# A change to a kernel

A Trainium2 kernel in raw Bass. Each change is traced through the code before it is run; then its result is given, and at the end why.

## The inputs

From the reference program:

~~~python
D_MODEL = 2048
BATCH = 1
SEQ = 256
DEPTH = 1
GRID_W = 64
CTX_LEN = 256
N_MIXERS = 3
N_LAYERS_A = (DEPTH + 2) // N_MIXERS
N_LAYERS_B = (DEPTH + 1) // N_MIXERS
N_LAYERS_C = DEPTH // N_MIXERS
NORM_EPS = 1e-6
ROPE_THETA = 10000.0
SSM_D_INNER = 2 * D_MODEL
SSM_HEAD_DIM = 64
SSM_HEADS = SSM_D_INNER // SSM_HEAD_DIM
SSM_STATE = 128
SSM_GROUPS = 8
SSM_CONV = 3
SSM_CHUNK = 128
SSM_CONV_DIM = SSM_D_INNER + 2 * SSM_GROUPS * SSM_STATE
SSM_IN_DIM = SSM_D_INNER + SSM_CONV_DIM + 2 * SSM_HEADS
HEAD_DIM = 128
WIN_HEADS = D_MODEL // HEAD_DIM
WIN_KV_HEADS = 4
WINDOW = 128
BLOCK = 128
DIFF_HEADS = D_MODEL // (2 * HEAD_DIM)
MOE_GROUPS = 4
MOE_EXPERTS_PER_GROUP = 8
MOE_EXPERTS = MOE_GROUPS * MOE_EXPERTS_PER_GROUP
MOE_TOP_K = 2
MOE_D_FF = D_MODEL // 4
MOE_BLOCK = 128
F32 = jnp.float32
kernel_name = "hybrid_ssd_swa_diffattn_hmoe_dit"
~~~

The reference program's inputs, by name, type and shape:

~~~text
x: float32 [1, 256, 2048]
c: float32 [1, 2048]
ctx: float32 [1, 256, 2048]
c_ctx: float32 [2048]
ada_w: float32 [1, 2048, 12288]
ada_b: float32 [1, 12288]
norm_g: float32 [1, 2, 2048]
ssm_w_in: float32 [1, 2048, 10368]
ssm_conv_w: float32 [1, 3, 6144]
ssm_conv_b: float32 [1, 6144]
ssm_a_log: float32 [1, 2, 64]
ssm_dt_bias: float32 [1, 2, 64]
ssm_d: float32 [1, 64]
ssm_norm_g: float32 [1, 4096]
ssm_w_out: float32 [1, 4096, 2048]
win_w_qkv: float32 [0, 2048, 3072]
win_q_g: float32 [0, 128]
win_k_g: float32 [0, 128]
win_sinks: float32 [0, 16]
win_w_out: float32 [0, 2048, 2048]
diff_w_qkv: float32 [0, 2048, 6144]
diff_q_g: float32 [0, 128]
diff_k_g: float32 [0, 128]
diff_lam: float32 [0, 4, 128]
diff_subln_g: float32 [0, 256]
diff_w_out: float32 [0, 2048, 2048]
moe_w_group: float32 [1, 2048, 4]
moe_b_group: float32 [1, 4]
moe_w_expert: float32 [1, 2048, 32]
moe_b_expert: float32 [1, 32]
moe_w_gate: float32 [1, 32, 2048, 512]
moe_w_up: float32 [1, 32, 2048, 512]
moe_w_down: float32 [1, 32, 512, 2048]
~~~

## The kernel

This version passes the check below. Parts that the changes do not touch are left out, as marked.

~~~python
from contextlib import ExitStack
import numpy as np
import concourse.bass as bass
from concourse import mybir
F32 = mybir.dt.float32
F32R = mybir.dt.float32r
I32 = mybir.dt.int32
U32 = mybir.dt.uint32
ALU = mybir.AluOpType
ACT = mybir.ActivationFunctionType
AX_X = mybir.AxisListType.X
P = 128
EPS = 1e-6
NEG = -1.0e30
CHUNKS = [("B", 0), ("C", 0), ("x", 0), ("z", 0), ("z", 1), ("x", 1), ("z", 2), ("z", 3), ("x", 2), ("x", 3)]
NCH = len(CHUNKS)
CONV_AT = {0: 0, 1: 1, 2: 2, 5: 3, 8: 4, 9: 5}
TURN_AT = {0: 0, 2: 1, 5: 2, 8: 3, 9: 4}
NCONV, NTURN = len(CONV_AT), len(TURN_AT)
TURN_BEFORE = {0: -1, 2: 1, 5: 0, 8: 2, 9: 3}
NADA = 8
ADA_STEP = {0: 0, 1: 1, 2: 2, 3: 3, 5: 4, 6: 5, 7: 6, 8: 7}
LOADS = [("w", 0)] + [t for n in range(NCH - 1) for t in [("w", n + 1)] + ([("a", ADA_STEP[n])] if n in ADA_STEP else [])]
RAW = 3
SLOTS = 64
def build(nc, t):
    D = t["x"].shape[2]
    L = t["x"].shape[1]
    LC = t["ctx"].shape[1]
    T = L + LC
    KC = D // P
    TT = L // P
    DI = t["ssm_norm_g"].shape[1]
    IC = DI // P
    HEADS = t["ssm_d"].shape[1]
    CD = t["ssm_conv_w"].shape[2]
    GN = (CD - DI) // 2
    GROUPS = GN // P
    R = HEADS // GROUPS
    GC = IC // GROUPS
# ... lines 41 to 45 left out
    ADA1 = 2 * KC
    ADA2 = 4 * KC
    NB1 = ADA1 // 4
    assert L == 256 and LC == 256 and R == 8 and GC == 4 and ADA2 == NADA * GROUPS and TT == 2
    FRONT = ADA1 + 1
    FSLOT = [0, 1, 2, 3, 4, 5, 6] * 2 + [7, 8, 3, 4, 5, 6, 7, 8, 3, 4, 5, 6, 7, 8, 4, 6, 7, 8, 4]
    FNTH = [FSLOT[:pos].count(FSLOT[pos]) for pos in range(len(FSLOT))]
    PRE = RAW * FSLOT.count(0)
    assert len(FSLOT) == FRONT and FSLOT.count(0) == FSLOT.count(1) == FSLOT.count(2)
    BLOCK_PAIRS = [(j, NB1 // 2 + j) for j in range(NB1 // 2)]
    A1_ORDER = [blk for pair in BLOCK_PAIRS for blk in pair]
    DT_POS = 4 * NB1 // 2
# ... lines 58 to 63 stand in the diff
    NQ = 4
    NT = 2 * NQ + FC
    WC = 3 * P
    w_in = t["ssm_w_in"][0].rearrange("(k p) n -> p k n", p=P)
# ... lines 68 to 74 stand in the diff
    Z0, X0, B0, C0, DT0 = 0, DI, 2 * DI, 2 * DI + GN, 2 * DI + 2 * GN
    def w_in_at(g, n):
        kind, c = CHUNKS[n]
        return {"z": Z0 + 512 * g + P * c, "x": X0 + 512 * g + P * c, "B": B0 + P * g, "C": C0 + P * g}[kind]
    def conv_col(g, n):
        kind, c = CHUNKS[n]
        return {"x": GC * g + c, "B": IC + g, "C": IC + GROUPS + g}[kind]
    with ExitStack() as ctx:
        def sb(name, shape, dt=F32):
            return ctx.enter_context(nc.sbuf_tensor(name, shape, dt))
        def sem(name):
            return ctx.enter_context(nc.semaphore(name))
        ident = sb("ident", [P, P])
        ones = sb("ones", [P, P])
# ... lines 89 to 93 left out
        adab = packs[:, 0, 0:96]
        g0col, g1col = packs[:, 1, 96:112], packs[:, 1, 112:128]
        ngcol = packs[:, 2, 96:128]
# ... lines 97 to 102 left out
        arow = sb("arow", [P, 512])
# ... lines 104 to 108 left out
        ssq = sb("ssq", [P, 8])
        rms = sb("rms", [P, 8])
        rstd = sb("rstd", [P, 8])
# ... lines 112 to 117 left out
        def at(name, kb, shape, dt=F32):
            size = int(np.prod(shape[1:])) * 4
            assert kb * KB + size <= ARENA, name
            return nc.alloc_sbuf_tensor_at(name, shape, dt, offset=base + int(kb * KB))
        hTh = at("hTh", 0, [P, KC, T], F32R)
        hTl = at("hTl", 32, [P, KC, T], F32R)
        raw = at("raw", 64, [P, RAW, D])
        whi = at("whi", 88, [P, 2, D], F32R)
        wlo = at("wlo", 104, [P, 2, D], F32R)
# ... lines 127 to 132 left out
        zs = at("zs", 164, [P, GC, L])
        dx = at("dx", 168, [P, GC, L])
        st = at("st", 172, [P, 2, 512])
        bT = at("bT", 176, [P, L])
        cT = at("cT", 177, [P, L])
# ... lines 138 to 147 stand in the diff
        prow = at("prow", 184, [P, 3, P])
        sqr0 = at("sqr0", 186, [P, D])
        dtw = at("dtw", 120, [P, 8, T])
# ... lines 151 to 168 stand in the diff
        iota_r = at("iota_r", 194, [P, RPAD])
        strict = at("strict", 193, [P, P])
        iota_e = at("iota_e", 51, [P, NE])
        rt = at("rt", 48, [P, TT, 11, NE])
        pick = at("pick", 186, [P, TT, 3, NE])
# ... lines 174 to 185 stand in the diff
        gsb = at("gsb", 28, [P, FF])
        gTb = at("gTb", 184, [P, L])
# ... lines 188 to 194 left out
        banks = [ctx.enter_context(nc.psum_tensor(f"bank{i}", [P, 512], F32)) for i in range(8)]
        TURN, CBK, STK = banks[3], banks[4], [banks[5], banks[4]]
# ... lines 197 to 203 stand in the diff
        s_x = [sem(f"s_xin{i}") for i in range(2)]
        s_fr = [sem(f"s_fr{i}") for i in range(6)]
        s_const = sem("s_const")
        s_raw = [sem(f"s_raw{i}") for i in range(RAW)]
        s_ptr = sem("s_ptr")
        s_cvec = sem("s_cvec")
        s_ssq = sem("s_ssq")
        s_mean = sem("s_mean")
# ... lines 212 to 217 left out
        s_ada = [sem(f"s_adaq{i}") for i in range(4)]
# ... lines 219 to 222 left out
        s_hi = sem("s_hi")
        s_lo = sem("s_lo")
        s_win = sem("s_win")
        s_wh = sem("s_wh")
        s_drain = sem("s_drain")
        s_cvA = sem("s_cvA")
        s_cvB = sem("s_cvB")
        s_th = sem("s_th")
        s_prod = sem("s_prod")
        s_T = sem("s_T")
        s_Tev = sem("s_Tev")
# ... lines 234 to 255 left out
        s_st = sem("s_st")
        s_stev = sem("s_stev")
# ... lines 258 to 263 stand in the diff
        s_azero = sem("s_azero")
        s_asum = sem("s_asum")
        s_adaev = sem("s_adaev")
        s_ads = sem("s_ads")
        s_yld = [sem(f"s_yld{i}") for i in range(GROUPS)]
# ... lines 269 to 283 stand in the diff
        s_h2 = sem("s_h2")
        s_h2h = sem("s_h2h")
# ... lines 286 to 299 left out
        s_iota = sem("s_iota")
# ... lines 301 to 323 left out
        def a_view(slot):
            return raw[:, slot, :].rearrange("p (k n) -> p k n", k=4)
# ... lines 326 to 333 left out
        def raw_of(pos):
            return pos % RAW
# ... lines 336 to 341 left out
        def _(sp):
            def front_load(pos):
                if pos == DT_POS:
                    src = w_in[:, :, DT0:DT0 + P]
                    dst = front_tile(pos).rearrange("p (k n) -> p k n", k=KC)
                else:
                    a = pos - (pos > DT_POS)
                    src = ada_tile(A1_ORDER[a // 4], a % 4)
                    dst = front_tile(pos).rearrange("p (k n) -> p k n", k=4)
# ... lines 351 to 369 left out
            def slot_free(g, pos, first):
# ... lines 371 to 377 left out
                if kind == "w":
                    sp.wait_ge(s_lo, NCH * bg + (n + 2))
                else:
                    for i in range(4):
                        sp.wait_ge(s_ada[i], NADA * bg + (ADA1 + n + 1))
            def group_loads(g, first=False):
                for pos, (kind, n) in enumerate(LOADS):
# ... lines 385 to 387 left out
                    if kind == "w" and CHUNKS[n] == ("z", 0):
                        src = w_in[:, :, bass.ds(g * 256 + g * 256, P)]
                    elif kind == "w":
                        src = w_in[:, :, bass.ds(w_in_at(g, n), P)]
                    else:
                        src = ada_tile(2 * g + (NB1 + n // 4), n % 4)
                    sp.dma_start(a_view(raw_of(pos)) if kind == "a" else w_view(raw, raw_of(pos)), src).then_inc(s_raw[raw_of(pos)], 16)
            group_loads(0, first=True)
            with sp.Fori(1, GROUPS) as g:
# ... lines 397 to 429 stand in the diff
                             src[e, :, QW * q:QW * q + QW, :].rearrange("o p c n -> (o p) c n")).then_inc(s_wt[j], 16)
# ... lines 431 to 437 stand in the diff
                if j == 6:
# ... lines 439 to 441 left out
                up_gate(slice(0, 1), j)
            sp.wait_ge(s_xg, KC)
            for f in range(FC):
                down(slice(0, 1), f)
# ... lines 446 to 459 left out
            for q in range(4 * TT):
                nb, tt = q % 4, q // 4
                sp.wait_ge(s_acc2, nblk * (4 * TT) + (4 + q + 1))
                sp.dma_start(t["out"][0, tt * P:(tt + 1) * P, nb * 512:nb * 512 + 512], x1[:, tt, nb * 512:nb * 512 + 512]).then_inc(s_out[q % 2], 16)
# ... lines 464 to 466 left out
        def _(pool):
            pool.memset(ident[:, :], 0.0).then_inc(s_const, 1)
            pool.memset(ones[:, :], 1.0).then_inc(s_const, 1)
# ... lines 470 to 476 left out
            pool.affine_select(out=tri_lo[:, :], in_=ones[:, :], compare_op=ALU.is_ge, fill=0.0, base=0,
# ... lines 478 to 480 left out
            for i in range(2):
                rows = slice(HEADS * i, HEADS * (i + 1))
                pool.dma_start(cum_d[rows, :], dtw[rows, 6, 0:L]).then_inc(s_yst[i], 16)
            for i in range(2):
                pool.wait_ge(s_yst[i], 16)
            def load_bc(s, hf):
                for d in range(2):
# ... lines 488 to 524 stand in the diff
                      allow_small_or_imprecise_dtypes=True).then_inc(s_iota, 1)
            pool.affine_select(out=strict[:, :], in_=ones[:, :], compare_op=ALU.is_gt, fill=0.0, base=0,
# ... lines 527 to 529 left out
        def _(act):
# ... lines 531 to 546 left out
            act.activation(cth[:, :, :], cvec[:, :, :], ACT.Tanh).then_inc(s_cvec, 1)
# ... lines 548 to 575 left out
            act.activation(whi[:, 0, :], front_tile(DT_POS), ACT.Copy).then_inc(s_hi, 1)
# ... lines 577 to 580 left out
            def conv_first(g, n):
                width = T if CHUNKS[n][0] in "Bx" else L
                act.wait_ge(s_win, NCH * g + (n + 2))
                if not (isinstance(g, int) and g == 0 and n < 2):
                    act.wait_ge(s_prod, NCH * g + (n - 1))
                col = conv_col(g, n)
                act.activation(cv[:, n % 2, 0:width], banks[(n + 1) % 2][:, 0:width], ACT.Identity,
                               scale=tapc[:, 1, bass.ds(col, 1)], bias=tapc[:, 3, bass.ds(col, 1)]).then_inc(s_cvA, 1)
# ... lines 589 to 591 left out
            act.activation(dtw[:, 1, :], dtw[:, 1, :], ACT.Exp, scale=-1.0).then_inc(s_dexp, 1)
# ... lines 593 to 597 left out
            act.activation(dtw[:, 3, :], dtw[:, 2, :], ACT.Ln).then_inc(s_dln, 1)
# ... lines 599 to 607 stand in the diff
                if n == 0:
                    act.activation(btok[:, :, :], TURN[:, 0:2 * P].rearrange("p (t n) -> p t n", t=2), ACT.Copy).then_inc(s_Tev, 1)
                else:
                    c = CHUNKS[n][1]
                    act.activation(xtok[:, :, P * c:P * c + P], TURN[:, :].rearrange("p (t n) -> p t n", t=4), ACT.Copy).then_inc(s_Tev, 1)
            def decays(s, hf):
# ... lines 614 to 617 left out
                if hf == 1:
                    for h in range(2):
                        act.wait_ge(s_y[h], GC * s + 2)
                act.activation(ce[:, :, :], bc[:, :, :], ACT.Exp).then_inc(s_ebc, 1)
            def steps(g, w, ssd):
                s = g - 1
                for n in range(NCH):
                    if w and n in (4, 9):
                        ada_row(g, n // 9)
                    if w and n + 1 < NCH and not (isinstance(g, int) and g == 0 and n < 2):
                        conv_hi(g, n + 1)
# ... lines 629 to 634 stand in the diff
                        tanh_of(g, n - 1)
                    if n == 0 and ssd:
                        tanh_of(s, NCH - 1)
                    if w and n in CONV_AT:
                        if not (isinstance(g, int) and g == 0 and n == 0):
                            conv_first(g, n)
                    if ssd and n == 0:
                        turn_store(s, 8)
                    if ssd and n == 1:
                        turn_store(s, 9)
                    if ssd and n == 2:
                        act.wait_ge(s_st, s + 1)
                        act.activation(st[:, 0, :], STK[0][:, :], ACT.Copy)
                        act.activation(st[:, 1, :], STK[1][:, :], ACT.Copy).then_inc(s_stev, 1)
                    if w and n in (2, 4, 7):
                        turn_store(g, {2: 0, 4: 2, 7: 5}[n])
            def ada_row(g, j):
                for i in range(4):
                    act.wait_ge(s_ada[i], NADA * g + (ADA1 + 4 * j + 4))
                if not (isinstance(g, int) and g == 0 and j == 0):
                    act.wait_ge(s_asum, 2 * g + j)
                act.activation(arow[:, :], ADAK[:, :], ACT.Copy).then_inc(s_adaev, 1)
            steps(0, True, False)
            with act.Fori(1, GROUPS - 1) as g:
# ... lines 659 to 677 stand in the diff
            act.activation(rms[:, 6:8], ssq[:, 4:6], ACT.Sqrt).then_inc(s_rms, 1)
            for k in range(1, KC, 2):
                act.wait_ge(s_h2t, k + 1)
                act.activation(h2T[:, k, :], banks[k % 2][:, 0:L], ACT.Copy).then_inc(s_h2tA, 1)
            for tt in range(TT):
                act.activation(h2h[:, tt, :], h2[:, tt, :], ACT.Copy).then_inc(s_h2h, 1)
# ... lines 684 to 690 left out
            for k in range(1, KC, 2):
                act.wait_ge(s_xg, k + 1)
                act.activation(xgT[:, k, 0:ROWS], banks[4 + k % 4][:, :], ACT.Copy).then_inc(s_xgA, 1)
            act.wait_ge(s_tab, 1)
            nblk = act.value_load(itab[0:1, 2 * P:2 * P + 1], min_val=2, max_val=P)
            def expert(b):
                for h in range(2):
                    act.wait_ge(s_gu[h], b * NQ + NQ)
                act.activation(gsb[:, :], banks[0][:, :], ACT.Copy).then_inc(s_gc, 1)
# ... lines 700 to 706 left out
        def _(dve):
# ... lines 708 to 757 left out
            def rest(k):
                dve.wait_ge(s_hh, k + 1)
                dve.tensor_tensor(hTl[:, k, :], xnT[:, k, :], hTh[:, k, :].bitcast(F32), ALU.subtract).then_inc(s_hl, 1)
# ... lines 761 to 766 left out
            def lo(m, slot, raw_tile, free=True):
                dve.wait_ge(s_hi, m + 1)
# ... lines 769 to 774 stand in the diff
            ada_rows(2)
# ... lines 776 to 778 left out
            conv_lo(0, 0)
# ... lines 780 to 783 left out
            dve.memset(ADAK[:, :], 0.0).then_inc(s_azero, 1)
            conv_lo(0, 1)
            def store(g, n):
                kind, c = CHUNKS[n]
                dve.wait_ge(s_th, NCH * g + (n + 1))
                if kind == "C":
                    if not (isinstance(g, int) and g == 0):
                        dve.wait_ge(s_cb, g)
                    dst, w = cT[:, :], L
# ... lines 793 to 803 stand in the diff
                    dve.wait_ge(s_prod, NCH * g + (n + 1))
                    dve.tensor_copy(bT[:, :], slx[:, n % 2, 0:L]).then_inc(s_bT, 1)
            def skip_term(g, n):
                c = CHUNKS[n][1]
                dve.wait_ge(s_prod, NCH * g + (n + 1))
                dve.tensor_scalar(dx[:, c, :], slx[:, n % 2, 0:L], dcol[:, bass.ds(GC * g + c, 1)], None, ALU.mult).then_inc(s_dx, 1)
            def differences(s, hf):
                i = 2 * s + (hf + 1)
                dve.wait_ge(s_bc, 32 * i)
                if hf == 1:
                    for h in range(2):
                        dve.wait_ge(s_y[h], GC * s + 2)
# ... lines 816 to 837 left out
            def scaled_x(s):
                dve.wait_ge(s_Tev, NTURN * s + NTURN)
# ... lines 840 to 849 left out
            def finish(s, c):
# ... lines 851 to 860 stand in the diff
                dve.tensor_tensor(cbm[:, 0, 0:P], c0[:, 0:P], tri_up[:, :], ALU.mult)
# ... lines 862 to 866 left out
            def drain(g, n):
                kind = CHUNKS[n][0]
                slot, bank = n % 2, banks[(n + 1) % 2]
                if kind == "z":
                    dve.wait_ge(s_win, NCH * g + (n + 2))
                    dve.tensor_scalar(cv[:, slot, 0:L], bank[:, 0:L], 0.5, None, ALU.mult).then_inc(s_drain, 1)
# ... lines 873 to 882 left out
                dve.scalar_tensor_tensor(o[:, :, 0:L - 1], u[:, :, 1:L], tapc[:, 2, bass.ds(col, 1)], o[:, :, 0:L - 1],
                                         ALU.mult, ALU.add).then_inc(s_drain, 1)
# ... lines 885 to 911 left out
            dve.tensor_tensor(dtw[:, WX, 0:LC], dtw[:, WX, 0:LC], dtw[:, SP_, L:T], ALU.mult).then_inc(s_dec, 1)
# ... lines 913 to 918 left out
            def steps(g, w, ssd):
                s = g - 1
# ... lines 921 to 928 stand in the diff
                        dve.tensor_copy(tokg[:, :, :, :], tokm[:, :, :, bass.ds(R * s, R)]).then_inc(s_tg, 1)
                        dve.wait_ge(s_prod, NCH * s + 2)
# ... lines 931 to 933 left out
                    if ssd and n == 4:
# ... lines 935 to 937 left out
                    if ssd and n == 7:
# ... lines 939 to 961 left out
                    if ssd and n == 1:
                        scaled_x(s)
            def ada_columns(g, j):
                dve.wait_ge(s_asum, 2 * g + (j + 1))
                col = packs[:, 0, bass.ds(GROUPS * g + (ADA1 + 4 * j), 4)]
                dve.tensor_tensor(col, ADAC[:, 8 * j:8 * j + 8:2], col, ALU.add).then_inc(s_ads, 1)
            dve.wait_ge(s_const, 6)
            steps(0, True, False)
            with dve.Fori(1, GROUPS - 1) as g:
# ... lines 971 to 1010 stand in the diff
            dve.reciprocal(rstd[:, 6:8], rms[:, 6:8]).then_inc(s_rstd, 1)
            dve.wait_ge(s_rstd, 3)
            for tt in range(TT):
                dve.scalar_tensor_tensor(h2[:, tt, :], x1[:, tt, :], rstd[:, 6 + tt:7 + tt], scale_b[:, :],
                                         ALU.mult, ALU.mult).then_inc(s_h2a, 1)
                dve.wait_ge(s_h2a, tt + 1)
                dve.tensor_tensor(h2[:, tt, :], h2[:, tt, :], shift_b[:, :], ALU.add).then_inc(s_h2, 1)
# ... lines 1018 to 1118 left out
            def add_rows(b, tt):
                for nb in range(4):
                    cols = slice(512 * nb, 512 * nb + 512)
# ... lines 1122 to 1157 left out
        def _(pe):
# ... lines 1159 to 1240 left out
            def turn(g, n):
                i = NTURN * g + TURN_AT[n]
                pe.wait_ge(s_prod, NCH * g + (n + 1))
                if not (isinstance(g, int) and g == 0 and n == 0):
                    pe.wait_ge(s_Tev, i)
                if n == 0:
                    tiles = [(0, L), (1, L + P)]
                else:
                    tiles = [(q, P * q) for q in range(4)]
                for q, a in tiles:
                    last = pe.transpose(TURN[:, P * q:P * q + P], slx[:, n % 2, a:a + P], ident[:, :])
                last.then_inc(s_T, 1)
# ... lines 1253 to 1282 left out
            def c_times_b(g):
                pe.wait_ge(s_bT, g + 1)
                pe.wait_ge(s_prod, NCH * g + 2)
                if isinstance(g, int) and g == 0:
                    pe.wait_ge(s_tokm, 1)
                else:
                    pe.wait_ge(s_stev, g)
# ... lines 1290 to 1292 left out
            def ada_tile_sum(g, j):
                pos = POS[("a", j)]
                pe.wait_ge(s_raw[raw_of(pos)], raw_count(group_raw(g), pos))
                if j % 4 == 0:
                    if isinstance(g, int) and g == 0 and j == 0:
                        pe.wait_ge(s_azero, 1)
                    else:
                        pe.wait_ge(s_ads, 2 * g + j // 4)
                for i in range(4):
                    pe.matmul(ADAK[32 * i:32 * i + 2, :], cvec[:, 4 * (j % 4) + i, :], a_view(raw_of(pos))[:, i, :],
                              start=(j % 4 == 0), stop=(j % 4 == 3), tile_position=(0, 32 * i)).then_inc(s_ada[i], 1)
            def ada_columns(g, j):
                pe.wait_ge(s_adaev, 2 * g + (j + 1))
# ... lines 1306 to 1314 stand in the diff
                        if isinstance(g, int) and g == 0 and n == 1:
                            pe.wait_ge(s_dtx, 1)
                        else:
                            pe.wait_ge(s_drain, NCH * g + (n - 1))
# ... lines 1319 to 1325 stand in the diff
                    if w and n in (2, 4, 7):
                        turn(g, {2: 0, 4: 2, 7: 5}[n])
                    if ssd and n in (3, 6):
# ... lines 1329 to 1336 left out
            steps(0, True, False)
            with pe.Fori(1, GROUPS - 1) as g:
# ... lines 1339 to 1368 stand in the diff
                    pe.wait_ge(s_h2tV if k % 2 == 0 else s_h2tA, k // 2)
                for tt in range(TT):
                    last = pe.transpose(banks[k % 2][:, P * tt:P * tt + P], h2[:, tt, P * k:P * k + P], ident[:, :])
# ... lines 1372 to 1472 left out
~~~

## The check

Each version is built for the chip and then run in the instruction-level simulator with its race detector on. The run must end, and the outputs must be finite and agree with the reference within bounds. A version can fail by a data race, a semaphore race, a deadlock, NaN or inf, wrong values, a read of memory that it has not written, or a refusal by the build. The simulator fills memory that was never written with NaN and refuses most reads of bytes that still belong to an earlier tile.

## Change 1, to the kernel above

~~~diff
--- before.py
+++ after.py
@@ -58,6 +58,11 @@
     SMALL = 9
     assert PRE % RAW == 0 and len(LOADS) % RAW == 0
     OUT0 = PRE + len(LOADS) * GROUPS
+    OTILES = [(nb, q) for nb in range(2) for q in range(GROUPS - 1)] + [(0, GROUPS - 1), (1, GROUPS - 1)]
+    OTILES += [(nb, q) for nb in range(2, 4) for q in range(GROUPS)]
+    NOT = len(OTILES)
+    OLAST = {nb: max(i for i, x in enumerate(OTILES) if x[0] == nb) for nb in range(4)}
+    M_END = 1 + NCH * GROUPS + NOT
     M_OUT = 1 + NCH * GROUPS
     HALF = R // 2
     QW = KC // 4
@@ -68,7 +73,7 @@
     ada_w = t["ada_w"][0].rearrange("(k p) n -> p k n", p=P)
     def ada_tile(blk, q):
         return ada_w[:, 4 * q:4 * q + 4, bass.ds(512 * blk, 512)]
-    w_out = t["ssm_w_out"][0].rearrange("(k p) n -> k p n", p=P)
+    w_out = t["ssm_w_out"][0].rearrange("(k p) n -> p k n", p=P)
     w_gate = t["moe_w_gate"][0].rearrange("e (p c) n -> e p c n", c=KC)
     w_up = t["moe_w_up"][0].rearrange("e (p c) n -> e p c n", c=KC)
     w_down = t["moe_w_down"][0].rearrange("e (f p) n -> e p f n", p=P)
@@ -138,10 +143,12 @@
         cT2 = at("cT2", 178, [P, L])
         btok = at("btok", 179, [P, TT, P])
         cv = at("cv", 180, [P, 2, T])
-        th = at("th", 184, [P, 2, T])
+        th = at("th", 184, [P, 2, L])
+        yhb = at("yhb", 186, [P, 2, L], F32R)
         slx = at("slx", 188, [P, 2, T])
         cbm = at("cbm", 192, [P, 2, WC])
         ybuf = at("ybuf", 195, [P, 2, L])
+        ylb = at("ylb", 195, [P, 2, L], F32R)
         xrows = at("xrows", 120, [P, 4, D])
         fr = [at(f"fr{i}", kb, [P, D]) for i, kb in enumerate((16, 24, 48, 56, 136, 144))]
         xnT = at("xnT", 152, [P, KC, T])
@@ -151,18 +158,17 @@
         a1rows = at("a1rows", 186, [P, 2, 512])
         cpad = at("cpad", 194, [P, KC, 32])
         drow = at("drow", 196, [P, HEADS])
-        yraw = at("yraw", 0, [P, IC, L])
-        yh = at("yh", 32, [P, IC, L], F32R)
-        yl = at("yl", 120, [P, IC, L], F32R)
+        yh = at("yh", 0, [P, IC, L], F32R)
+        yl = at("yl", 32, [P, IC, L], F32R)
         ysq = at("ysq", 152, [P, 2, L])
-        a2row = at("a2row", 154, [ADA2, P])
-        a2c = at("a2c", 156, [P, ADA2])
+        a2c = arow[:, 0:ADA2]
+        a2row = arow[0:ADA2, P:2 * P]
         gate_b = at("gate_b", 164, [P, D])
         scale_b = at("scale_b", 172, [P, D])
         shift_b = at("shift_b", 180, [P, D])
-        x1 = at("x1", 0, [P, TT, D])
-        h2 = at("h2", 16, [P, TT, D])
-        sqr1 = at("sqr1", 120, [P, D])
+        x1 = at("x1", 136, [P, TT, D])
+        h2 = at("h2", 120, [P, TT, D])
+        sqr1 = at("sqr1", 0, [P, D])
         h2T = at("h2T", 32, [P, KC, L])
         rw = at("rw", 188, [P, KC, NG + NE])
         rbias = at("rbias", 190.5, [P, NG + NE])
@@ -174,12 +180,12 @@
         rs = at("rs", 184, [P, 12, NE])
         ridx = at("ridx", 187, [P, TT, 2, 8], U32)
         onehot = at("onehot", 32, [P, TT, ROWS], F32R)
-        h2h = at("h2h", 120, [P, TT, D], F32R)
-        h2l = at("h2l", 136, [P, TT, D], F32R)
+        h2h = at("h2h", 0, [P, TT, D], F32R)
+        h2l = at("h2l", 16, [P, TT, D], F32R)
         tokdiag = at("tokdiag", 36, [P, TT, 4, P])
         tokrow = at("tokrow", 40, [P, 4, L])
         xgT = at("xgT", 52, [P, KC, RPAD])
-        wt = [at(f"wt{j}", kb, [P, D]) for j, kb in enumerate((88, 96, 104, 112, 152, 160, 168, 176, 120, 128, 136, 144))]
+        wt = [at(f"wt{j}", kb, [P, D]) for j, kb in enumerate((88, 96, 104, 112, 152, 160, 168, 176, 120, 128, 0, 8))]
         osb = at("osb", 16, [P, 2, 512])
         gate5_h = at("gate5_h", 24, [P, 2, 512])
         xe = at("xe", 44, [P, KC, SLOTS])
@@ -197,7 +203,8 @@
         ADAK = banks[2]
         ADAC = banks[2][:, 0:16]
         cum_d = nc.dram_tensor("cum_d", (P, L), F32, kind="Internal").ap()
-        y_d = nc.dram_tensor("y_d", (DI, L), F32, kind="Internal").ap()
+        yh_d = nc.dram_tensor("yh_d", (DI, L), F32, kind="Internal").ap()
+        yl_d = nc.dram_tensor("yl_d", (DI, L), F32, kind="Internal").ap()
         mod_d = nc.dram_tensor("mod_d", (ADA2, P), F32, kind="Internal").ap()
         s_pack = sem("s_pack")
         s_small = sem("s_small")
@@ -258,6 +265,8 @@
         s_y = [sem(f"s_y{h}") for h in range(2)]
         s_fin1 = sem("s_fin1")
         s_fin2 = sem("s_fin2")
+        s_fin3 = sem("s_fin3")
+        s_yout = sem("s_yout")
         s_yst = [sem(f"s_yst{i}") for i in range(2)]
         s_a1e = sem("s_a1e")
         s_a1T = sem("s_a1T")
@@ -269,15 +278,13 @@
         s_ysq = sem("s_ysq")
         s_yss = sem("s_yss")
         s_yt = sem("s_yt")
-        s_yh = sem("s_yh")
-        s_yl = sem("s_yl")
+        s_ysum = sem("s_ysum")
         s_a2 = sem("s_a2")
         s_a2T = sem("s_a2T")
         s_a2r = sem("s_a2r")
         s_mod = sem("s_mod")
         s_modb = sem("s_modb")
         s_xres = sem("s_xres")
-        s_wo = sem("s_wo")
         s_x1a = sem("s_x1a")
         s_x1 = sem("s_x1")
         s_h2a = sem("s_h2a")
@@ -397,33 +404,32 @@
                 group_loads(g)
             def y_load(g):
                 for i in range(2):
-                    sp.wait_ge(s_yst[i], 16 * 2 * (g + 1) + 16)
-                sp.dma_start(yraw[:, GC * g:GC * g + GC, :],
-                             y_d[512 * g:512 * g + 512, :].rearrange("(c p) t -> p c t", p=P)).then_inc(s_yld[g], 16)
-            sp.wait_ge(s_win, M_OUT)
-            for g in range(GROUPS - 1):
-                y_load(g)
-            for k in range(IC):
-                if k < RAW:
-                    bk, bn = LOADS[len(LOADS) - RAW + k]
+                    sp.wait_ge(s_yst[i], 16 * 4 * (g + 1) + 16)
+                for src, dst in ((yh_d, yh), (yl_d, yl)):
+                    sp.dma_start(dst[:, GC * g:GC * g + GC, :].bitcast(F32),
+                                 src[512 * g:512 * g + 512, :].rearrange("(c p) t -> p c t", p=P)).then_inc(s_yld[g], 16)
+            for i, (nb, q) in enumerate(OTILES):
+                if i < RAW:
+                    bk, bn = LOADS[len(LOADS) - RAW + i]
                     if bk == "w":
                         sp.wait_ge(s_lo, NCH * (GROUPS - 1) + bn + 2)
                     else:
-                        for i in range(4):
-                            sp.wait_ge(s_ada[i], NADA * (GROUPS - 1) + ADA1 + bn + 1)
+                        for c in range(4):
+                            sp.wait_ge(s_ada[c], NADA * (GROUPS - 1) + ADA1 + bn + 1)
                 else:
-                    sp.wait_ge(s_lo, M_OUT + k - RAW + 1)
-                sp.dma_start(raw[:, (OUT0 + k) % RAW, :], w_out[k]).then_inc(s_raw[(OUT0 + k) % RAW], 16)
-                if k == 2:
+                    sp.wait_ge(s_lo, M_OUT + i - RAW + 1)
+                sp.dma_start(a_view(raw_of(OUT0 + i)), w_out[:, 4 * q:4 * q + 4, 512 * nb:512 * nb + 512]).then_inc(s_raw[raw_of(OUT0 + i)], 16)
+                if i == RAW - 1:
+                    sp.wait_ge(s_win, M_OUT)
+                    for g in range(GROUPS - 1):
+                        y_load(g)
+                if i == OLAST[0] - 1:
                     y_load(GROUPS - 1)
-                    sp.wait_ge(s_fin2, IC)
+                    sp.dma_start(x1[:, :, :], t["x"][0].rearrange("(t p) d -> p t d", p=P)).then_inc(s_xres, 16)
                     sp.dma_start(rw[:, :, 0:NG], t["moe_w_group"][0].rearrange("(k p) n -> p k n", p=P)).then_inc(s_rwl, 16)
                     sp.dma_start(rw[:, :, NG:NG + NE], t["moe_w_expert"][0].rearrange("(k p) n -> p k n", p=P)).then_inc(s_rwl, 16)
                     sp.dma_start(rbias[:, 0:NG], t["moe_b_group"][0].partition_broadcast(P)).then_inc(s_rwl, 16)
                     sp.dma_start(rbias[:, NG:NG + NE], t["moe_b_expert"][0].partition_broadcast(P)).then_inc(s_rwl, 16)
-            sp.wait_ge(s_yl, IC)
-            sp.wait_ge(s_yss, IC)
-            sp.dma_start(x1[:, :, :], t["x"][0].rearrange("(t p) d -> p t d", p=P)).then_inc(s_xres, 16)
             def up_gate(e, j):
                 src, q = (w_gate, w_up)[j % 2], j // 2
                 sp.dma_start(wt[j][:, :].rearrange("p (c n) -> p c n", c=QW),
@@ -431,7 +437,7 @@
             def down(e, f):
                 sp.dma_start(wt[2 * NQ + f][:, :], w_down[e, :, f:f + 1, :].rearrange("o p f n -> (o p) (f n)")
                              ).then_inc(s_wt[2 * NQ + f], 16)
-            sp.wait_ge(s_wo, IC)
+            sp.wait_ge(s_win, M_END)
             for j in range(2 * NQ):
                 if j == 4:
                     sp.wait_ge(s_x1, 4 * TT)
@@ -488,37 +494,46 @@
                     src = cum_d[bass.ds(R * s + (d * HEADS + HALF * hf), HALF), :].rearrange("a b -> (a b)").partition_broadcast(P)
                     dst = bc[:, d * HALF:(d + 1) * HALF, :].rearrange("p a b -> p (a b)")
                     pool.dma_start(dst, src).then_inc(s_bc, 16)
-            def group_io(s):
+            def bc_other_half(s):
                 pool.wait_ge(s_seg, 2 * s + 1)
                 pool.wait_ge(s_ebc, 2 * s + 1)
                 load_bc(s, 1)
+            def y_stores(s):
                 for c in range(GC):
-                    pool.wait_ge(s_fin2, GC * s + c + 1)
-                    pool.dma_start(y_d[bass.ds(512 * s + P * c, P), :], ybuf[:, c % 2, :]).then_inc(s_yst[c % 2], 16)
+                    pool.wait_ge(s_yout, GC * s + c + 1)
+                    pool.dma_start(yh_d[bass.ds(512 * s + P * c, P), :], yhb[:, c % 2, :].bitcast(F32)).then_inc(s_yst[c % 2], 16)
+                    pool.dma_start(yl_d[bass.ds(512 * s + P * c, P), :], ylb[:, c % 2, :].bitcast(F32)).then_inc(s_yst[c % 2], 16)
             load_bc(0, 0)
             with pool.Fori(0, GROUPS - 1) as s:
-                group_io(s)
+                bc_other_half(s)
+                y_stores(s)
                 pool.wait_ge(s_seg, 2 * s + 2)
                 pool.wait_ge(s_ebc, 2 * s + 2)
                 load_bc(s + 1, 0)
-            group_io(GROUPS - 1)
+            bc_other_half(GROUPS - 1)
             pool.wait_ge(s_a2r, 1)
             pool.dma_start(mod_d[:, :], a2row[:, :]).then_inc(s_mod, 16)
+            y_stores(GROUPS - 1)
             pool.wait_ge(s_mod, 16)
-            pool.wait_ge(s_fin2, IC)
+            for i in range(2):
+                pool.wait_ge(s_yst[i], 16 * 4 * GROUPS + 16)
             for i, dst in enumerate((gate_b, shift_b, scale_b)):
                 pool.dma_start(dst[:, :], mod_d[KC * i:KC * i + KC, :].rearrange("a b -> (a b)").partition_broadcast(P)).then_inc(s_modb, 16)
             for k in range(IC):
                 if k % GC == 0:
-                    pool.wait_ge(s_yld[k // GC], 16)
+                    pool.wait_ge(s_yld[k // GC], 32)
+                if k > 0:
+                    pool.wait_ge(s_yss, k)
+                yk = ysq[:, 1 if k == 0 else 0, :]
+                pool.tensor_tensor(yk, yh[:, k, :].bitcast(F32), yl[:, k, :].bitcast(F32), ALU.add).then_inc(s_ysum, 1)
+                pool.wait_ge(s_ysum, k + 1)
                 if k == 0:
-                    pool.tensor_tensor(ysq[:, 1, :], yraw[:, 0, :], yraw[:, 0, :], ALU.mult).then_inc(s_yss, 1)
+                    pool.tensor_tensor(yk, yk, yk, ALU.mult).then_inc(s_yss, 1)
                     continue
-                pool.wait_ge(s_yss, k)
-                pool.tensor_tensor(ysq[:, 0, :], yraw[:, k, :], yraw[:, k, :], ALU.mult).then_inc(s_ysq, 1)
+                pool.tensor_tensor(yk, yk, yk, ALU.mult).then_inc(s_ysq, 1)
                 pool.wait_ge(s_ysq, k)
                 pool.tensor_tensor(ysq[:, 1, :], ysq[:, 1, :], ysq[:, 0, :], ALU.add).then_inc(s_yss, 1)
-            pool.wait_ge(s_wo, IC)
+            pool.wait_ge(s_win, M_END)
             pool.iota(iota_r[:, :], pattern=[[1, RPAD]], base=0, channel_multiplier=0,
                       allow_small_or_imprecise_dtypes=True).then_inc(s_iota, 1)
             pool.iota(iota_e[:, :], pattern=[[1, NE]], base=0, channel_multiplier=0,
@@ -599,9 +614,23 @@
             act.wait_ge(s_cumr, 1)
             act.activation(dtw[:, 7, 0:LC], dtw[:, 6, L:T], ACT.Exp, scale=-1.0, bias=tot[:, 0:1]).then_inc(s_dw, 1)
             def tanh_of(g, n):
-                w = T if CHUNKS[n][0] in "Bx" else L
                 act.wait_ge(s_drain, NCH * g + (n + 1))
-                act.activation(th[:, n % 2, 0:w], cv[:, n % 2, 0:w], ACT.Tanh).then_inc(s_th, 1)
+                if CHUNKS[n][0] in "Bx":
+                    if not (isinstance(g, int) and (g == 0 and TURN_BEFORE[n] <= 0)):
+                        act.wait_ge(s_T, NTURN * g + TURN_BEFORE[n])
+                    act.activation(slx[:, n % 2, :], cv[:, n % 2, :], ACT.Tanh).then_inc(s_th, 1)
+                else:
+                    act.activation(th[:, n % 2, :], cv[:, n % 2, 0:L], ACT.Tanh).then_inc(s_th, 1)
+            def out_hi(i):
+                nb, q = OTILES[i]
+                m = M_OUT + i
+                act.wait_ge(s_raw[raw_of(OUT0 + i)], 16 * ((OUT0 + i) // RAW + 1))
+                act.wait_ge(s_wh, m - 1)
+                act.wait_ge(s_lo, m - 1)
+                for j in range(4):
+                    last = act.activation(whi[:, m % 2, 512 * j:512 * j + 512], raw[:, raw_of(OUT0 + i), 512 * j:512 * j + 512], ACT.Copy,
+                                          scale=ngcol[:, 4 * q + j:4 * q + j + 1])
+                last.then_inc(s_hi, 1)
             def turn_store(g, n):
                 i = TURN_AT[n]
                 act.wait_ge(s_T, NTURN * g + (i + 1))
@@ -629,6 +658,10 @@
                     if w and n + 1 == NCH:
                         if not (isinstance(g, int) and g == GROUPS - 1):
                             conv_hi(g + 1, 0)
+                        else:
+                            out_hi(0)
+                    if not w:
+                        out_hi(n + 1)
                     if ssd and n in (0, 4):
                         decays(s, n // 4)
                     if n > 0 and w:
@@ -659,19 +692,12 @@
                 steps(g, True, True)
             steps(GROUPS - 1, True, True)
             steps(GROUPS, False, True)
-            for k in range(IC):
-                if k % GC == 0:
-                    act.wait_ge(s_yld[k // GC], 16)
-                act.activation(yh[:, k, :], yraw[:, k, :], ACT.Copy, scale=ngcol[:, k:k + 1]).then_inc(s_yh, 1)
-                m = M_OUT + k
-                act.wait_ge(s_raw[(OUT0 + k) % RAW], 16 * ((OUT0 + k) // RAW + 1))
-                if k >= 2:
-                    act.wait_ge(s_wo, k - 1)
-                act.activation(whi[:, m % 2, :], raw[:, (OUT0 + k) % RAW, :], ACT.Copy).then_inc(s_hi, 1)
+            for i in range(NCH + 1, NOT):
+                out_hi(i)
             act.wait_ge(s_mean, 2)
             act.activation(rms[:, 4:6], ssq[:, 0:2], ACT.Sqrt).then_inc(s_rms, 1)
             for tt in range(TT):
-                act.wait_ge(s_x1, 4 * (tt + 1))
+                act.wait_ge(s_x1, 7 + tt)
                 act.wait_ge(s_ssq, 4 + tt)
                 act.activation(sqr1[:, :], x1[:, tt, :], ACT.Square, accum_out=ssq[:, 2 + tt:3 + tt]).then_inc(s_ssq, 1)
             act.wait_ge(s_mean, 3)
@@ -769,6 +795,16 @@
                 if free:
                     dve.wait_ge(s_win, m - 1)
                 dve.tensor_tensor(wlo[:, slot, :], raw_tile, whi[:, slot, :].bitcast(F32), ALU.subtract).then_inc(s_lo, 1)
+            def out_lo(i):
+                nb, q = OTILES[i]
+                m = M_OUT + i
+                dve.wait_ge(s_hi, m + 1)
+                dve.wait_ge(s_win, m - 1)
+                for j in range(4):
+                    cols = slice(512 * j, 512 * j + 512)
+                    last = dve.scalar_tensor_tensor(wlo[:, m % 2, cols], raw[:, raw_of(OUT0 + i), cols], ngcol[:, 4 * q + j:4 * q + j + 1],
+                                                    whi[:, m % 2, cols].bitcast(F32), ALU.mult, ALU.subtract)
+                last.then_inc(s_lo, 1)
             def conv_lo(g, n):
                 lo(NCH * g + (n + 1), (n + 1) % 2, raw[:, raw_of(POS[("w", n)]), :],
                    free=not (isinstance(g, int) and g == 0 and n == 0))
@@ -793,11 +829,9 @@
                 elif kind == "z":
                     dst, w = zs[:, c, :], L
                 else:
-                    i = NTURN * g + TURN_BEFORE[n]
-                    if not (isinstance(g, int) and (g == 0 and TURN_BEFORE[n] <= 0)):
-                        dve.wait_ge(s_T, i)
                     dst, w = slx[:, n % 2, :], T
-                dve.scalar_tensor_tensor(dst, th[:, n % 2, 0:w], 1.0, cv[:, n % 2, 0:w], ALU.add, ALU.mult).then_inc(s_prod, 1)
+                src = dst if kind in "Bx" else th[:, n % 2, :]
+                dve.scalar_tensor_tensor(dst, src, 1.0, cv[:, n % 2, 0:w], ALU.add, ALU.mult).then_inc(s_prod, 1)
                 if kind == "B":
                     if not (isinstance(g, int) and g == 0):
                         dve.wait_ge(s_cb, g)
@@ -851,10 +885,14 @@
                 for h in range(2):
                     dve.wait_ge(s_y[h], GC * s + (c + 1))
                 dve.wait_ge(s_dx, GC * s + (c + 1))
-                dve.wait_ge(s_yst[c % 2], 32 * s + (16 * (c // 2) + 16))
+                dve.wait_ge(s_yst[c % 2], 64 * s + (32 * (c // 2) + 16))
                 dve.tensor_tensor(ybuf[:, c % 2, :], banks[6 + c % 2][:, 0:L], dx[:, c, :], ALU.add).then_inc(s_fin1, 1)
                 dve.wait_ge(s_fin1, GC * s + (c + 1))
                 dve.tensor_tensor(ybuf[:, c % 2, :], ybuf[:, c % 2, :], zs[:, c, :], ALU.mult).then_inc(s_fin2, 1)
+                dve.wait_ge(s_fin2, GC * s + (c + 1))
+                dve.tensor_copy(yhb[:, c % 2, :], ybuf[:, c % 2, :]).then_inc(s_fin3, 1)
+                dve.wait_ge(s_fin3, GC * s + (c + 1))
+                dve.tensor_tensor(ylb[:, c % 2, :], ybuf[:, c % 2, :], yhb[:, c % 2, :].bitcast(F32), ALU.subtract).then_inc(s_yout, 1)
             def masked(g):
                 dve.wait_ge(s_cb, g + 1)
                 c0, c1 = CBK[:, 0:L], CBK[:, L:2 * L]
@@ -921,8 +959,21 @@
                 for n in range(NCH):
                     if w and n + 1 < NCH and not (isinstance(g, int) and g == 0 and n < 2):
                         conv_lo(g, n + 1)
-                    if w and n + 1 == NCH and not (isinstance(g, int) and g == GROUPS - 1):
-                        conv_lo(g + 1, 0)
+                    if w and n + 1 == NCH:
+                        if not (isinstance(g, int) and g == GROUPS - 1):
+                            conv_lo(g + 1, 0)
+                        else:
+                            out_lo(0)
+                    if not w:
+                        out_lo(n + 1)
+                    if not w and n == 1:
+                        dve.wait_ge(s_ads, 2 * GROUPS)
+                        dve.tensor_copy(a2c, adab[:, ADA1:ADA1 + ADA2]).then_inc(s_a2, 1)
+                        dve.wait_ge(s_a2, 1)
+                        dve.scalar_tensor_tensor(a2c[:, 2 * KC:3 * KC], a2c[:, 2 * KC:3 * KC], 1.0, g1col, ALU.add, ALU.mult).then_inc(s_a2, 1)
+                    if not w and n == 3:
+                        dve.wait_ge(s_a2T, 1)
+                        dve.tensor_copy(a2row, ADAK[0:ADA2, 0:P]).then_inc(s_a2r, 1)
                     if w and n == 5:
                         ada_columns(g, 0)
                     if ssd and n == 0:
@@ -971,40 +1022,36 @@
                 steps(g, True, True)
             steps(GROUPS - 1, True, True)
             steps(GROUPS, False, True)
-            dve.wait_ge(s_ads, 2 * GROUPS)
-            dve.tensor_copy(a2c[:, :], adab[:, ADA1:ADA1 + ADA2]).then_inc(s_a2, 1)
-            dve.wait_ge(s_a2, 1)
-            dve.scalar_tensor_tensor(a2c[:, 2 * KC:3 * KC], a2c[:, 2 * KC:3 * KC], 1.0, g1col, ALU.add, ALU.mult).then_inc(s_a2, 1)
-            dve.wait_ge(s_a2T, 1)
-            dve.tensor_copy(a2row[:, :], banks[3][0:ADA2, 0:P]).then_inc(s_a2r, 1)
-            for k in range(IC):
-                dve.wait_ge(s_yh, k + 1)
-                dve.scalar_tensor_tensor(yl[:, k, :], yraw[:, k, :], ngcol[:, k:k + 1], yh[:, k, :].bitcast(F32),
-                                         ALU.mult, ALU.subtract).then_inc(s_yl, 1)
-                m = M_OUT + k
-                dve.wait_ge(s_hi, m + 1)
-                if k >= 2:
-                    dve.wait_ge(s_wo, k - 1)
-                dve.tensor_tensor(wlo[:, m % 2, :], raw[:, (OUT0 + k) % RAW, :], whi[:, m % 2, :].bitcast(F32),
-                                  ALU.subtract).then_inc(s_lo, 1)
-            dve.wait_ge(s_wo, IC)
-            dve.wait_ge(s_modb, 48)
-            dve.wait_ge(s_yss, IC)
-            for q in range(8):
-                tt, nb = q // 4, slice(q % 4 * 512, q % 4 * 512 + 512)
-                dve.tensor_tensor(h2[:, tt, nb], banks[q][:, :], gate_b[:, nb], ALU.mult).then_inc(s_x1a, 1)
-                if q == 3:
-                    dve.wait_ge(s_yt, 1)
-                    dve.tensor_scalar(ssq[:, 0:2], banks[0][:, 0:2], 1.0 / DI, EPS, ALU.mult, ALU.add).then_inc(s_mean, 1)
+            def leave(nb):
+                dve.wait_ge(s_win, M_OUT + OLAST[nb] + 1)
+                for tt in range(TT):
+                    dve.tensor_tensor(h2[:, tt, 512 * nb:512 * nb + 512], banks[2 * nb + tt][:, :], gate_b[:, 512 * nb:512 * nb + 512],
+                                      ALU.mult).then_inc(s_x1a, 1)
+            def residual(nb, tt):
+                cols = slice(512 * nb, 512 * nb + 512)
+                dve.scalar_tensor_tensor(x1[:, tt, cols], h2[:, tt, cols], rstd[:, 4 + tt:5 + tt], x1[:, tt, cols],
+                                         ALU.mult, ALU.add).then_inc(s_x1, 1)
+            for i in range(NCH + 1, NOT):
+                out_lo(i)
+                if i == OLAST[0] + 2:
+                    dve.wait_ge(s_modb, 48)
+                for nb in range(3):
+                    if i == OLAST[nb] + 2:
+                        leave(nb)
+            dve.wait_ge(s_yt, 1)
+            dve.tensor_scalar(ssq[:, 0:2], banks[0][:, 0:2], 1.0 / DI, EPS, ALU.mult, ALU.add).then_inc(s_mean, 1)
             dve.wait_ge(s_rms, 2)
             dve.reciprocal(rstd[:, 4:6], rms[:, 4:6]).then_inc(s_rstd, 1)
             dve.wait_ge(s_rstd, 2)
+            dve.wait_ge(s_x1a, 6)
+            dve.wait_ge(s_xres, 16)
+            for tt in range(TT):
+                for nb in range(3):
+                    residual(nb, tt)
+            leave(3)
             dve.wait_ge(s_x1a, 8)
-            dve.wait_ge(s_xres, 16)
-            for q in range(8):
-                tt, nb = q // 4, slice(q % 4 * 512, q % 4 * 512 + 512)
-                dve.scalar_tensor_tensor(x1[:, tt, nb], h2[:, tt, nb], rstd[:, 4 + tt:5 + tt], x1[:, tt, nb],
-                                         ALU.mult, ALU.add).then_inc(s_x1, 1)
+            for tt in range(TT):
+                residual(3, tt)
             dve.wait_ge(s_ssq, 6)
             dve.tensor_scalar(ssq[:, 4:6], ssq[:, 2:4], 1.0 / D, EPS, ALU.mult, ALU.add).then_inc(s_mean, 1)
             dve.wait_ge(s_rms, 3)
@@ -1306,9 +1353,35 @@
                 for i in range(4):
                     last = pe.matmul(ADAC[:, 8 * j + 2 * i:8 * j + 2 * i + 2], arow[:, P * i:P * i + P], sel[:, :], start=True, stop=True)
                 last.then_inc(s_asum, 1)
+            def out_tile(i):
+                nb, q = OTILES[i]
+                m = M_OUT + i
+                if q == 0:
+                    pe.wait_ge((s_drain, s_a2r, s_stev, s_fin1)[nb], (NCH * GROUPS, 1, GROUPS, IC)[nb])
+                if q == 0 and nb == 1:
+                    pe.wait_ge(s_Tev, NTURN * GROUPS)
+                pe.wait_ge(s_yld[q], 32)
+                pe.wait_ge(s_hi, m + 1)
+                for a, ring in ((yh, whi), (yl, whi), (yh, wlo)):
+                    if ring is wlo:
+                        last.then_inc(s_wh, 1)
+                        pe.wait_ge(s_lo, m + 1)
+                    for j in range(4):
+                        for tt in range(TT):
+                            last = pe.matmul(banks[2 * nb + tt][:, :], a[:, 4 * q + j, P * tt:P * tt + P], ring[:, m % 2, 512 * j:512 * j + 512],
+                                             start=(q == 0 and j == 0 and a is yh and ring is whi),
+                                             stop=(q == GROUPS - 1 and j == 3 and ring is wlo))
+                last.then_inc(s_win, 1)
             def steps(g, w, ssd):
                 s = g - 1
                 for n in range(NCH):
+                    if not w and n == 0:
+                        turn(s, 8)
+                    if not w:
+                        out_tile(n)
+                    if not w and n == 2:
+                        pe.wait_ge(s_a2, 2)
+                        pe.transpose(ADAK[0:ADA2, 0:P], a2c, ident[:, :]).then_inc(s_a2T, 1)
                     if w and not (isinstance(g, int) and g == 0 and n == 0):
                         m = NCH * g + (n + 1)
                         pe.wait_ge(s_hi, m + 1)
@@ -1319,7 +1392,7 @@
                         project(banks[(n + 1) % 2], (n + 1) % 2, T if CHUNKS[n][0] in "Bx" else L, s_win, m)
                         if isinstance(g, int) and g == 0 and n == 2:
                             dt_turn()
-                    if ssd and n in (0, 1):
+                    if ssd and (n == 1 or (n == 0 and w)):
                         turn(s, (8, 9)[n])
                     if ssd and n == 2:
                         states(s)
@@ -1339,30 +1412,14 @@
                 steps(g, True, True)
             steps(GROUPS - 1, True, True)
             steps(GROUPS, False, True)
-            pe.wait_ge(s_Tev, NTURN * GROUPS)
-            pe.wait_ge(s_a2, 2)
-            pe.transpose(banks[3][0:ADA2, 0:P], a2c[:, :], ident[:, :]).then_inc(s_a2T, 1)
-            pe.wait_ge(s_stev, GROUPS)
-            pe.wait_ge(s_a2r, 1)
-            pe.wait_ge(s_fin1, IC)
-            for k in range(IC):
-                m = M_OUT + k
-                for ys_, seen, ring in ((yh, s_yh, whi), (yl, s_yl, whi), (yh, s_lo, wlo)):
-                    if ring is wlo:
-                        pe.wait_ge(s_lo, m + 1)
-                    else:
-                        pe.wait_ge(seen, k + 1)
-                        pe.wait_ge(s_hi, m + 1)
+            for i in range(NCH, NOT):
+                out_tile(i)
+                if i == NOT - 3:
+                    pe.wait_ge(s_yss, IC)
+                    pe.wait_ge(s_x1a, 2)
                     for tt in range(TT):
-                        for nb in range(4):
-                            last = pe.matmul(banks[4 * tt + nb][:, :], ys_[:, k, P * tt:P * tt + P], ring[:, m % 2, 512 * nb:512 * nb + 512],
-                                             start=(k == 0 and ys_ is yh and ring is whi), stop=(k == IC - 1 and ring is wlo))
-                last.then_inc(s_wo, 1)
-            pe.wait_ge(s_yss, IC)
-            pe.wait_ge(s_x1a, 1)
-            for tt in range(TT):
-                last = pe.matmul(banks[0][:, tt:tt + 1], ysq[:, 1, P * tt:P * tt + P], ones[:, 0:1], start=True, stop=True)
-            last.then_inc(s_yt, 1)
+                        last = pe.matmul(banks[0][:, tt:tt + 1], ysq[:, 1, P * tt:P * tt + P], ones[:, 0:1], start=True, stop=True)
+                    last.then_inc(s_yt, 1)
             pe.wait_ge(s_h2, TT)
             for k in range(KC):
                 if k >= 2:
~~~

### Trace

1. Hunks in order.
- Constants: OTILES, NOT, OLAST, M_END; `w_out` becomes p k n.
- SBUF: `th` shrinks to [P,2,L]; `yhb` at 186, `ylb` over `ybuf`; `yh`/`yl` at 0/32; `a2c`/`a2row` go into `arow`; x1, h2, sqr1, h2h, h2l, wt[10], wt[11] move.
- DRAM: `y_d` becomes `yh_d`, `yl_d`. Semaphores: s_fin3, s_yout, s_ysum in; s_yh, s_yl, s_wo out.
- SP: output weight tiles, y loads, x1 load. Pool: two stores per chunk, squares of yh+yl.
- ACT: tanh of B/x into `slx`; `out_hi`. DVE: `out_lo`, split of y, `leave`, `residual`, the a2 work. PE: `out_tile`, a2 transpose in bank 2, moved `s_yt` sums.

2. Tile list. nb 0 and 1 with q 0..6 give i=0..13, then (0,7), (1,7) are 14 and 15; nb 2 is 16..23, nb 3 is 24..31. NOT=32, OLAST = 14, 15, 23, 31, M_OUT=81, M_END=113. Row blocks are k=4q+j, 0..31 = IC. `a_view` holds four 512-wide pieces and `whi[:, m % 2, 512*j...]` reads the same pieces, so shapes agree. The gain moves to the weight's row: `scale=ngcol[:, 4*q+j...]`, and `out_lo` forms raw*g − whi. The algebra is preserved.

3. Does the ring reuse hold? `out_hi` waits `s_wh >= m-1` and `s_lo >= m-1`: for m=83 both readers of slot 1 at m=81 are past, since PE raises s_wh after the yh and yl passes. `out_lo` waits `s_win >= m-1`, so wlo of m-2 is consumed. The increments by `project` on s_wh are left out; a count one lower would only delay ACT by one tile, with no cycle. Raw slots: OUT0%3=0 and the last loads are a6, w9, a7; i=0 and 2 wait on s_ada, i=1 on s_lo 81; i=3 waits s_lo 82, tile 0's lo. Closed.

4. Is y loaded over live hTh/hTl? `sp.wait_ge(s_win, M_OUT)` precedes the loads, so all 81 projections have read 0..64 KB. Store counts: 16 from cum_d, then per group and parity two chunks × two DMAs × 16 = 64; `16*4*(g+1)+16` matches. `finish` waits 64s+32(c//2)+16: at s=7, c=2, 496, the total of all DMAs issued so far on that parity. No later DMA can fill that count, because the next store needs this finish. Hence no partial-completion trap of the kind the Trainium skill's DMA page describes for two in-flight DMAs on one semaphore. s_yld takes two DMAs and is waited at 32.

5. `ylb` aliases `ybuf` exactly; the subtraction is elementwise in place, after `s_fin2` and `s_fin3` waits. `yhb[c%2]` is rewritten only after the same s_yst wait. `th` ends at 186, yhb covers 186..188, slx starts at 188.

6. ACT now writes `slx`. PE readers: TURN_BEFORE gives for n=0 5g-1 (turn 8 of the previous group), n=2 5g+1, n=5 5g (turn 9), n=8 5g+2, n=9 5g+3; each is the previous user of that slot. Does ACT hang there? turn(s,8) is issued at PE n=0, while tanh_of(g,0) is at ACT n=1; turn(s,9) at n=1, needed at ACT n=6. Acyclic. DVE readers (bT copy, skip_term) must be covered by the s_drain wait. Their places in DVE's `steps` are left out, so the order of skip_term(s,8) against drain(g,0) cannot be read. The printed `store` itself waits s_th and writes in place before s_prod, so true data flow is right.

7. PSUM. nb 0 takes banks 0,1 after s_drain 80; nb 1 banks 2,3 after s_a2r and s_Tev 40; nb 2 banks 4,5 after s_stev 8, whose ACT copies are the last state reads; nb 3 banks 6,7 after s_fin1 32. `start` occurs once per bank, at q=0, j=0, first pass; each bank is a whole-row group, so no second group clears its bits. The a2 transpose writes bank 2 at n=2, before tile 7 opens it, and DVE's copy is held by s_a2r.

8. Last SSD pass for deadlock. ACT n=0 out_hi(1) needs s_wh 81 and load 1. PE n=0: turn(7,8), tile 0 (needs s_yld[0], from SP after load 2). SP then sits at y_load(6), which needs finishes of steps(7) only. n=1: tile 1, turn(7,9); ACT n=1 out_hi(2) needs tile 0. DVE n=1 out_lo(2) needs s_win 82, tile 0; then s_ads 16. Where ada_columns(7,1) is issued by DVE is left out; PE's own next-group tile sum waits the same count at its step 0, which points to an early place. PE n=2 waits s_a2 2 after tile 2, whose lo is DVE n=1 and issued first. DVE n=3 out_lo(4) needs s_win 84 (tile 2), then s_a2T. Pool waits s_a2r before group 7's stores; finish(7,2) needs those, but the second half of bc is decayed only at ACT n=4, after DVE n=3. SP i=13 needs tile 10's lo, issued at DVE n=9; y_load(7) then needs finishes from that same pass. No loop appears.

9. arow reuse: a2c covers columns 0..63 and a2row 128..255. DVE's s_ads 16 follows s_asum 16, so PE's reads of arow are over, and ACT's write before them.

10. The tail. leave(0) sits at i=16 and waits s_win 96 = tile 14; s_modb 48 precedes it. PE after tile 29 waits s_x1a 2, so bank 0 is empty when the sums land; DVE reads them after s_yt. Squares on Pool: k=0 fills ysq[1], later k use ysq[0], each step waiting s_ysum, s_ysq, s_yss; the sum of yh+yl is without gain, as RMS needs. s_x1 reaches 7 at residual(3,0), when tt=0 is complete, and 8 for tt=1, matching `7 + tt`. SP's wait of 4*TT=8 still agrees.

11. Moved tiles. x1 136..152 loads after full s_yst, when all SSD chunks are finished. gate/scale/shift (164..188) come after the same wait, yhb included. h2 120..136 is written by leave(0), after tile 14, which needed group 7's y. sqr1 at 0 follows s_x1 7, so PE's last tile and Pool's sums are past. h2h at 0 and wt[10], wt[11] at 0 and 8: down loads follow `sp.wait_ge(s_xg, KC)`, the gather that reads h2h. wt[8], wt[9] over h2 close by that line too. h2l shares 16..32 with osb and gate5_h; the gate5_h load is left out. rw at 188 over slx is after s_yst. Ring bytes 88..120 go to wt[0..3] after M_END.

12. Operands: Pool adds SBUF only; DMAs move bitcast F32 both sides; scale operands are [P,1]. No printed line breaks a rule. The riskiest new access is ACT's tanh into `slx`, closed for PE by `act.wait_ge(s_T, NTURN * g + TURN_BEFORE[n])` and for DVE only through s_drain and unprinted order. The forecast is a pass, with a race on slx the leading alternative.

Verdict before the run: it passes the check (chance of passing: 73 in 100).

### Result

The version passed the check. It also gave the right result on a Trainium2 chip.

## Why change 1 passed

A near version failed with a data race:

~~~text
RaceCondition: Single-core race (core 0)
WRITE(sqr1_96) without proper synchronization with prior op WRITE(xgT_112) which is Pool instruction #213, but this WRITE is only synchronized with Pool instructions through #209.
Prior Instruction I-1124 :  PL Memset out=[dt.float32@xgT_112_set+512:[[9216, 128], [576, 16], [1, 64]]] mode=Const constant=0  update:S[s_iota]++1
Current Instruction I-1952 : ACT Activation wait:S[s_ssq]>=4 out=[dt.float32@sqr1_96_set:[[2048, 128], [1, 2048]], dt.float32@ssq_set+2:[[8, 128], [1, 1]]] in=[dt.float32@x1_94_set:[[4096, 128], [1, 2048]], 0, 1, 0] func=ActivationFunctionType.Square  update:S[s_ssq]++1
~~~

From that version to this one:

~~~diff
--- before.py
+++ after.py
@@ -169,5 +169,5 @@
         x1 = at("x1", 136, [P, TT, D])
         h2 = at("h2", 120, [P, TT, D])
-        sqr1 = at("sqr1", 52, [P, D])
+        sqr1 = at("sqr1", 0, [P, D])
         h2T = at("h2T", 32, [P, KC, L])
         rw = at("rw", 188, [P, KC, NG + NE])
~~~

The change moves the scratch `sqr1` from 120 to 0, over `yh`, whose readers are PE's `out_tile` and Pool's yh+yl sums. ACT's first write there waits `s_x1` at `7 + tt`.

The seventh increment is `residual(3, 0)`. DVE issues it behind `leave(3)`, which waits `s_win` 113, the last output tile. It is also behind `dve.wait_ge(s_yt, 1)`, and PE raises `s_yt` only after `pe.wait_ge(s_yss, IC)`. PE's and Pool's reads of `yh` are therefore over.

The near version put `sqr1` at 52..60 KB. The message gives `xgT` 9216 elements per partition, 36 KiB, so `xgT` spans 52..88 KB. Pool clears its pad columns after `s_win` M_END, raising `s_iota`, for which no printed ACT line waits before the square. The message says ACT is ordered with Pool only through #209, while the memset is #213. #209 is likely the last `s_yss` add, with two iotas and `strict` between, though the memset's line is left out. Offset 0 takes the scratch off `xgT`, so that wait is not needed.

The deciding rule comes from the message: overlapping writes on two engines need a wait that covers the earlier one.

`h2h` later reuses 0 on ACT itself. The pass, and the chip run reported with it, concern this placement; no chip run of the near version is shown.

The trace in hindsight. The forecast was right. Step 11 decided it: `sqr1` at 0 follows `s_x1` 7, which covers PE's last tile and Pool's sums. The recount agrees: OLAST 14, 15, 23, 31, M_OUT 81, M_END 113, the `s_yst` wait 496, and `s_win` 96 for tile 14. 

Step 6 left skip_term(s,8) against ACT's tanh into `slx` to left-out lines. Step 8 guessed an early place for ada_columns(7,1). Step 11 took the gather behind `s_xg` from unseen lines and left the gate5_h load open. The pass shows no race or hang at any of these in the simulator.

To carry over. When a scratch buffer is moved in a hand-placed arena, list every tenant of its new bytes by size, including clears that another engine issues early, and check that the writer's wait covers each earlier one and that none of their data is still needed.
